# A change to a kernel

A Trainium2 kernel in Tile. Each change is traced through the code before it is run; then its result is given, and at the end why.

## The inputs

From the reference program:

~~~python
D_MODEL = 1024
BATCH = 1
SEQ = 512
DEPTH = 1
PLE_DIM = 256
MLA_HEADS = 8
MLA_NOPE_DIM = 64
MLA_ROPE_DIM = 32
MLA_V_DIM = 64
Q_LORA_RANK = 384
KV_LORA_RANK = 256
SB_HEADS = 8
SB_HEAD_DIM = 64
MLA_WIDTH = MLA_HEADS * MLA_V_DIM
SB_WIDTH = SB_HEADS * SB_HEAD_DIM
MIX_WIDTH = MLA_WIDTH + SB_WIDTH
IN_SPLITS = (Q_LORA_RANK,
             Q_LORA_RANK + KV_LORA_RANK,
             Q_LORA_RANK + KV_LORA_RANK + MLA_ROPE_DIM,
             Q_LORA_RANK + KV_LORA_RANK + MLA_ROPE_DIM + SB_WIDTH,
             Q_LORA_RANK + KV_LORA_RANK + MLA_ROPE_DIM + 2 * SB_WIDTH)
IN_COLS = Q_LORA_RANK + KV_LORA_RANK + MLA_ROPE_DIM + 3 * SB_WIDTH
ROPE_THETA = 10000.0
Q_BLOCK = 128
N_EXPERTS = 32
TOP_K = 4
D_FF = 1024
SWIGLU_LIMIT = 7.0
SWIGLU_ALPHA = 1.702
EXPERT_BLOCK = 128
RMS_EPS = 1e-6
MAX_POS_OFFSET = 4096
kernel_name = "hybrid_mla_stickbreak_moe_ple"
_drawn_inputs = setup_inputs
def setup_inputs(seed: int = 0) -> dict:
    key = jax.random.key(seed)
    ks = jax.random.split(key, 24)
    def nrm(k, shape, scale):
        return jax.random.normal(k, shape, jnp.float32) * scale
    def gain(k, shape):
        return 1.0 + 0.05 * jax.random.normal(k, shape, jnp.float32)
    offsets = jax.random.randint(ks[2], (BATCH, 1), 0, MAX_POS_OFFSET, dtype=jnp.int32)
    positions = offsets + jnp.arange(SEQ, dtype=jnp.int32)[None, :]
    return {
        'x': nrm(ks[0], (BATCH, SEQ, D_MODEL), 1.0),
        'p': nrm(ks[1], (DEPTH, BATCH, SEQ, PLE_DIM), 1.0),
        'positions': positions,
        'w_in': nrm(ks[3], (DEPTH, D_MODEL, IN_COLS), D_MODEL ** -0.5),
        'g_attn': gain(ks[4], (DEPTH, D_MODEL)),
        'g_cq': gain(ks[5], (DEPTH, Q_LORA_RANK)),
        'w_uq': nrm(ks[6], (DEPTH, Q_LORA_RANK, MLA_HEADS * (MLA_NOPE_DIM + MLA_ROPE_DIM)), Q_LORA_RANK ** -0.5),
        'g_ckv': gain(ks[7], (DEPTH, KV_LORA_RANK)),
        'w_ukv': nrm(ks[8], (DEPTH, KV_LORA_RANK, MLA_HEADS * (MLA_NOPE_DIM + MLA_V_DIM)), KV_LORA_RANK ** -0.5),
        'g_out_mla': gain(ks[9], (DEPTH, MLA_WIDTH)),
        'g_out_sb': gain(ks[10], (DEPTH, SB_WIDTH)),
        'w_o': nrm(ks[11], (DEPTH, MIX_WIDTH, D_MODEL), MIX_WIDTH ** -0.5),
        'g_moe': gain(ks[12], (DEPTH, D_MODEL)),
        'w_router': nrm(ks[13], (DEPTH, D_MODEL, N_EXPERTS), D_MODEL ** -0.5),
        'b_router': nrm(ks[14], (DEPTH, N_EXPERTS), 0.01),
        'w_gu': nrm(ks[15], (DEPTH, N_EXPERTS, D_MODEL, 2 * D_FF), D_MODEL ** -0.5),
        'b_gu': nrm(ks[16], (DEPTH, N_EXPERTS, 2 * D_FF), 0.01),
        'w_dn': nrm(ks[17], (DEPTH, N_EXPERTS, D_FF, D_MODEL), D_FF ** -0.5),
        'b_dn': nrm(ks[18], (DEPTH, N_EXPERTS, D_MODEL), 0.01),
        'g_ple': gain(ks[19], (DEPTH, D_MODEL)),
        'w_ple_gate': nrm(ks[20], (DEPTH, D_MODEL, D_MODEL), D_MODEL ** -0.5),
        'w_ple_proj': nrm(ks[21], (DEPTH, PLE_DIM, D_MODEL), PLE_DIM ** -0.5),
        'g_final': gain(ks[22], (D_MODEL,)),
    }
def setup_inputs(seed=0):
    import zlib
    import numpy as np
    out = dict(_drawn_inputs(seed))
    spreads = {}
    factors = {'b_router': 2.859, 'b_gu': 8.0, 'b_dn': 8.0, 'g_ple': 8.0}
    for name, (base, spread) in spreads.items():
        noise = np.random.default_rng([zlib.crc32(name.encode()), seed]).standard_normal(out[name].shape)
        drawn = base * np.exp(spread * noise) if base else spread * noise
        out[name] = __import__('jax').numpy.asarray(drawn.astype(out[name].dtype))
    for name, factor in factors.items():
        out[name] = (out[name] * factor).astype(out[name].dtype)
    return out
~~~

## The kernel

This version passes the check below. Parts that the changes do not touch are left out, as marked.

~~~python
import math
from contextlib import ExitStack
import concourse.bass as bass
import concourse.tile as tile
from concourse import mybir
from concourse.bass import ds
from concourse._compat import with_exitstack
F32 = mybir.dt.float32
F16 = mybir.dt.float16
BF16 = mybir.dt.bfloat16
I32 = mybir.dt.int32
U32 = mybir.dt.uint32
AF = mybir.ActivationFunctionType
OP = mybir.AluOpType
AX = mybir.AxisListType
PSUM = bass.MemoryType.PSUM
P = 128
D = 1024
SEQ = 512
NT = SEQ // P
KD = D // P
NE = 32
TOPK = 4
EPS = 1e-6
SW = 256.0
SX = 16.0
S = SW * SX
# ... lines 28 to 34 left out
RUNS = [(20, 21), (22, 23)]
# ... lines 36 to 39 left out
LAST = len(RUNS) - 1
@with_exitstack
def hybrid_layer(ctx: ExitStack, tc: tile.TileContext, x, p, positions, w_in, g_attn, g_cq, w_uq, g_ckv,
                 w_ukv, g_out_mla, g_out_sb, w_o, g_moe, w_router, b_router, w_gu, b_gu, w_dn, b_dn,
                 g_ple, w_ple_gate, w_ple_proj, g_final, out):
    nc = tc.nc
    V, A, G, PE, SY = nc.vector, nc.scalar, nc.gpsimd, nc.tensor, nc.sync
# ... lines 47 to 53 left out
    ring = ctx.enter_context(tc.tile_pool(name="ring", bufs=1))
    small = ctx.enter_context(tc.tile_pool(name="small", bufs=2))
    s8p = ctx.enter_context(tc.tile_pool(name="s8p", bufs=2, reuse_waits="tile"))
# ... lines 57 to 66 left out
    HL = ring.tile([P, 6, 4096], F16, name="hl")
    turn = {"raw": 0, "hl": 0}
    def raw16(s_, dt=F32):
        t = RAW[:, 2 * s_:2 * s_ + 2].rearrange("p a b -> p (a b)")
        return t if dt is F32 else t.bitcast(dt)
    def hl16(s_=None):
        if s_ is None:
            s_ = turn["hl"] % 2
            turn["hl"] += 1
        return HL[:, 2 * s_:2 * s_ + 2]
    def load(ap, kk, n):
        v = raw16(turn["raw"] % 2)[:, :kk * n].rearrange("p (k n) -> p k n", k=kk)
        turn["raw"] += 1
        if ap is not None:
            SY.dma_start(v, ap)
        return v
    def split_pieces(v, n):
        t = hl16()
        hv, lv = (t[:, q].rearrange("p (k n) -> p k n", k=v.shape[1]) for q in range(2))
        w = v.shape[2] // n
        for m in range(n):
            q = slice(m * w, (m + 1) * w)
            A.activation(hv[:, :, q], v[:, :, q], AF.Copy, scale=SW)
            V.scalar_tensor_tensor(lv[:, :, q], v[:, :, q], SW, hv[:, :, q], op0=OP.mult, op1=OP.subtract)
        return hv, lv
    def split_steps(v, scales, key):
        kk, n = v.shape[1], v.shape[2]
# ... lines 94 to 96 left out
        for k in range(kk):
            A.activation(hv[:, k], v[:, k], AF.Copy, scale=scales[:, k:k + 1])
            V.scalar_tensor_tensor(lv[:, k], v[:, k], scales[:, k:k + 1], hv[:, k], op0=OP.mult, op1=OP.subtract)
            yield 0.6 * n
    def split(v, scales=None):
        kk, n = v.shape[1], v.shape[2]
        t = hl16()
        hv, lv = (t[:, q, :kk * n].rearrange("p (k n) -> p k n", k=kk) for q in range(2))
        if scales is None:
            for k in range(0, kk, -(-kk // 2)):
                q = slice(k, min(kk, k + -(-kk // 2)))
                A.activation(hv[:, q], v[:, q], AF.Copy, scale=SW)
                V.scalar_tensor_tensor(lv[:, q], v[:, q], SW, hv[:, q], op0=OP.mult, op1=OP.subtract)
        else:
            for k in range(kk):
                A.activation(hv[:, k], v[:, k], AF.Copy, scale=scales[:, k:k + 1])
# ... lines 113 to 115 left out
    def kview(ap):
        return ap.rearrange("(k p) f -> p k f", p=P)
    acc = cst.tile([P, NT, D], F32, name="acc")
    xv = x.rearrange("(i p) d -> p i d", p=P)
    for i in range(NT):
        SY.dma_start(acc[:, i], xv[:, i])
    wiv = kview(w_in)
    r_qs = load(None, KD, 512)
    for m in range(4):
        SY.dma_start(r_qs[:, :, m * P:(m + 1) * P], wiv[:, :, 672 + m * P:672 + (m + 1) * P])
# ... lines 126 to 128 left out
    rows, jp, posr = t_[:48, :P], t_[:, P:2 * P], t_[:NT, 2 * P:3 * P]
    r0 = 0
    gcol = {}
    for name, g in (("attn", g_attn), ("cq", g_cq), ("ckv", g_ckv), ("om", g_out_mla), ("os", g_out_sb),
                    ("moe", g_moe), ("ple", g_ple)):
        n = g.shape[1] // P
        A.dma_start(rows[r0:r0 + n], g[0].rearrange("(k p) -> k p", p=P))
# ... lines 136 to 139 left out
    V.tensor_scalar(identf, jp, 0.0, None, op0=OP.is_equal)
# ... lines 141 to 145 left out
    V.tensor_scalar(cmask, jp, 0.0, NEG, op0=OP.is_gt, op1=OP.mult)
    smask = ap_.tile([P, P], BF16, name="smask")
    V.tensor_scalar(smask, jp, 0.0, NEG, op0=OP.is_le, op1=OP.mult)
# ... lines 149 to 154 left out
    before = cst.tile([P, P], F16, name="before")
    V.tensor_scalar(before, jp, 0.0, None, op0=OP.is_gt)
    slots = cst.tile([P, P], F16, name="slots")
    G.iota(slots, pattern=[[1, P]], base=-SHIFT, channel_multiplier=0, allow_small_or_imprecise_dtypes=True)
# ... lines 159 to 169 left out
    def rstd_of(ss, n, mul=1.0, name="rs"):
        w = ss.shape[1]
# ... lines 172 to 177 left out
    def hl(hi, lo, src, scale):
        A.activation(hi, src, AF.Copy, scale=scale)
        V.scalar_tensor_tensor(lo, src, scale, hi, op0=OP.mult, op1=OP.subtract)
    def mm3(ps, ah, al, bh, bl, first, last):
        PE.matmul(ps, ah, bh, start=first, stop=False, skip_group_check=True)
        PE.matmul(ps, ah, bl, start=False, stop=False, skip_group_check=True)
        PE.matmul(ps, al, bh, start=False, stop=last, skip_group_check=True)
# ... lines 185 to 189 left out
    PE.transpose(gps[:, :r0], rows[:r0], identf[:r0, :r0])
# ... lines 191 to 221 left out
    junk = cst.tile([P, D], BF16, name="junk")
    epsc = cst.tile([P, 1], F32, name="epsc")
    V.memset(epsc, EPS)
    xs2 = [s8p.tile([P, 2, D], F32, name="xs", tag="s8") for _ in range(2)]
    xs = [xs2[i // 2][:, i % 2] for i in range(NT)]
    for i in range(NT):
        ss = small.tile([P, 1], F32, name="ss", bufs=4)
        A.activation(junk, acc[:, i], AF.Square, accum_out=ss)
        sq_ = A.activation(ss, ss, AF.Sqrt, scale=1.0 / D, bias=epsc)
# ... lines 231 to 239 left out
        ps = mmp("xtp")
# ... lines 241 to 243 left out
    sqh = s8p.tile([P, 8, SEQ], F16, name="sqh", tag="s8")
    sql = s8p.tile([P, 8, SEQ], F16, name="sql", tag="s8")
    def sb_unit(w, off, m, scale):
        ps = mmp()
# ... lines 248 to 250 left out
        hl(sqh[:, off + m], sql[:, off + m], ps, scale / S)
    def tok_proj(ps, ah, al, w, c0, c1):
        kk = w[0].shape[1]
        for k in range(kk):
            mm3(ps, ah[:, k], al[:, k], w[0][:, k, c0:c1], w[1][:, k, c0:c1], k == 0, k == kk - 1)
    def tok_steps(ps, ah, al, w, c0, c1):
        kk = w[0].shape[1]
        for k in range(kk):
            mm3(ps, ah[:, k], al[:, k], w[0][:, k, c0:c1], w[1][:, k, c0:c1], k == 0, k == kk - 1)
            yield 1.26 * (c1 - c0)
    def tk(t, i):
        return t[:, :, i * P:(i + 1) * P]
    t_ = raw16(3, F16).rearrange("p (a b) -> p a b", b=512)
    vsh, vsl, cqh, cql = t_[:, :4], t_[:, 4:8], t_[:, 8:11], t_[:, 11:14]
    def vs_unit(i, w):
        ps = mmp()
        tok_proj(ps, tk(uTh, i), tk(uTl, i), w, 0, 512)
        hl(vsh[:, i], vsl[:, i], ps, SX / S)
# ... lines 269 to 273 left out
    def c_unit(i, w, n, nr, th, tl):
        ps = mmp()
        yield from tok_steps(ps[:, :n + nr], tk(uTh, i), tk(uTl, i), w, 0, n + nr)
# ... lines 277 to 279 left out
        A.activation(cs[:, :n], ps[:, :n], AF.Copy, scale=1.0 / S)
        A.activation(junk[:, :n], ps[:, :n], AF.Square, scale=1.0 / S, accum_out=ss)
        r = rstd_of(ss, n)
        V.tensor_scalar(cs[:, :n], cs[:, :n], r, None, op0=OP.mult)
        if nr:
            V.tensor_scalar(kr[:, i], ps[:, n:n + nr], 1.0 / S, None, op0=OP.mult)
            rope(kr[:, i:i + 1], i, 1)
        def rest():
# ... lines 288 to 290 left out
            hl(tk(th, i), tk(tl, i), tp[:, :n].rearrange("p (k t) -> p k t", t=P), SX)
        later[i, n] = rest
# ... lines 293 to 298 left out
        V.tensor_tensor(t1, x2, sb, op=OP.mult)
        V.tensor_tensor(t2, x1, sb, op=OP.mult)
        V.tensor_tensor(x1, x1, cb, op=OP.mult)
        V.tensor_tensor(x2, x2, cb, op=OP.mult)
        V.tensor_tensor(x1, x1, t1, op=OP.subtract)
        V.tensor_tensor(x2, x2, t2, op=OP.add)
    wrt = ap_.tile([P, KD, NE], F32, name="wrt")
    SY.dma_start(wrt, kview(w_router[0]))
    brt = ap_.tile([P, NE], F32, name="brt")
    SY.dma_start(brt, b_router.to_broadcast([P, NE]))
# ... lines 309 to 312 left out
    btab = rm.tile([64, 2 * D], F16, name="btab")
# ... lines 314 to 325 left out
        V.tensor_reduce(ecol, t96, axis=AX.X, op=OP.add)
        V.memset(permbd, 0.0)
        V.tensor_tensor(st256, identf[:64, 0:2], identf[:64, 32:34], op=OP.add)
        V.tensor_scalar(st256, st256, SW, None, op0=OP.mult)
        V.tensor_tensor(wrt, wrt, gc("moe").rearrange("p (k o) -> p k o", o=1).to_broadcast([P, KD, NE]), op=OP.mult)
        V.tensor_scalar(brt, brt, SX, None, op0=OP.mult)
    def bias_l():
        later["bgr"] = load(None, 1, 2 * D)[:, 0]
        for q in range(2):
            SY.dma_start(later["bgr"][q * 32:(q + 1) * 32], b_gu)
    def bias_w():
        b = later["bgr"]
        for c in range(0, 2 * D, 512):
            t = ap_.tile([P, 512], F16, name="bth", tag="t16h", bufs=T16)[32:64]
            A.activation(btab[0:32, c:c + 512], b[0:32, c:c + 512], AF.Copy, scale=SX)
            A.activation(t, b[32:64, c:c + 512], AF.Copy, scale=SX)
            V.scalar_tensor_tensor(btab[32:64, c:c + 512], b[32:64, c:c + 512], SX, t, op0=OP.mult, op1=OP.subtract)
            yield 300
# ... lines 344 to 354 left out
    def kv_unit(i):
        t = ap_.tile([P, 8, 96], F32, name="kt", tag="qkt", bufs=2)
        V.tensor_copy(t[:, :, 64:], kr[:, i:i + 1].to_broadcast([P, 8, 32]))
        for hg in range(2):
            ps = mmp()
            yield from tok_steps(ps, tk(ckh, i), tk(ckl, i), wq["kv"], hg * 512, (hg + 1) * 512)
            v = ps.rearrange("p (h c) -> p h c", h=4)
            A.activation(t[:, hg * 4:(hg + 1) * 4, :64], v[:, :, :64], AF.Copy, scale=1.0 / S)
            vh = vmh[:, i, hg * 256:(hg + 1) * 256].rearrange("p (h c) -> p h c", h=4)
            vl = vml[:, i, hg * 256:(hg + 1) * 256].rearrange("p (h c) -> p h c", h=4)
            hl(vh, vl, v[:, :, 64:], SX / S)
        later["k", i] = lambda: head_transposes(t, tk(kT[0][:96], i), tk(kT[1][:96], i))
    qT = [hl16(2)[:, q].rearrange("p (h t) -> p h t", h=8) for q in range(2)]
    def q_unit(i):
        t = ap_.tile([P, 8, 96], F32, name="qt", tag="qkt", bufs=2)
        for hg in range(2):
            ps = mmp()
            yield from tok_steps(ps[:, :384], tk(cqh, i), tk(cql, i), wq["q"], hg * 384, (hg + 1) * 384)
            A.activation(t[:, hg * 4:(hg + 1) * 4], ps[:, :384].rearrange("p (h c) -> p h c", h=4), AF.Copy,
                         scale=1.0 / S)
        rope(t[:, :, 64:], i, 8)
        later["q", i] = lambda: head_transposes(t, tk(qT[0][:96], i), tk(qT[1][:96], i))
# ... lines 377 to 379 left out
    def sb_stages(i, hs, o):
# ... lines 381 to 398 left out
        def soft():
# ... lines 400 to 402 left out
            A.activation(t, t, AF.Exp, scale=-1.0)
# ... lines 404 to 409 left out
        def sums():
            for n in range(len(hs)):
                for j in range(i + 1):
                    for jj in range(j, i + 1):
                        for s_ in st["s"]:
                            PE.matmul(blk(st["z"], n, j), ntri if jj == j else nones, blk(s_, n, jj), start=False,
                                      stop=jj == i, skip_group_check=True)
        def probs():
# ... lines 418 to 420 left out
            A.activation(ah[:, :w], t, AF.Copy, scale=1024.0)
# ... lines 422 to 429 left out
        return scores, soft, sums, probs, pv
    mla_scale = 96 ** -0.5
    def mla_stages(i, hs, o, rsum):
# ... lines 433 to 435 left out
        def scores():
            qh, ql = (tk(t_, i) for t_ in qT)
# ... lines 438 to 443 left out
        def soft():
# ... lines 445 to 450 left out
            for m, h in enumerate(hs):
                A.activation(pt[:, m * n:(m + 1) * n], ps[:, m * n:(m + 1) * n], AF.Exp, scale=sc,
# ... lines 453 to 457 left out
        def parts():
# ... lines 459 to 467 left out
        return scores, soft, transposes, parts, pv
    def units(i):
        g = {3: 1, 2: 1, 1: 2, 0: 4}[i]
        if g > 1:
            return [list(range(a + b, a + b + 2 * g, 2)) for b in range(0, 8, 2 * g) for a in range(2)]
# ... lines 473 to 475 left out
    def fill(ns):
        while dense and ns > 0:
            d = dense[0]
            if callable(d):
                dense.pop(0)
# ... lines 481 to 485 left out
            except StopIteration:
                dense.pop(0)
# ... lines 488 to 496 left out
    def group_out(i, g):
        ps = acco.pop((i, g))
        o = ap_.tile([P, 512], F32, name="o", tag="qkt", bufs=2)
        if g == 0:
            rsum = rs_t.pop(i)
# ... lines 502 to 506 left out
        else:
            A.activation(o, ps.rearrange("p h d -> p (h d)"), AF.Copy, scale=1.0 / (1024.0 * SX))
# ... lines 509 to 511 left out
        V.tensor_scalar(o, o, r, None, op0=OP.mult)
# ... lines 513 to 522 left out
    def wo_unit(i, n):
        ps = mmp()
        yield from tok_steps(ps, *mT[i], wq["o", n], 0, 512)
        V.scalar_tensor_tensor(acc[:, i, n * 512:(n + 1) * 512], ps, 1.0 / S, acc[:, i, n * 512:(n + 1) * 512],
                               op0=OP.mult, op1=OP.add)
    def route_half(i, q, st, last=False):
# ... lines 529 to 536 left out
        if q:
# ... lines 538 to 540 left out
            G.tensor_scalar(r, r, 1.0 / D, EPS, op0=OP.mult, op1=OP.add)
            G.tensor_tensor(r, r, mhalf[:, :1], op=OP.pow)
        else:
            A.activation(st[q], tp, AF.Copy)
# ... lines 545 to 547 left out
    def route(i):
        st = {}
        route_half(i, 0, st)
        yield 450
        route_half(i, 1, st)
        yield 450
        ps = mmp("lps")
# ... lines 555 to 557 left out
        yield 900
        top()
        yield 50
    def beside(main, side):
        for n, m in enumerate(c for g in main for c in g):
            yield m
            if n % 4 == 3 and side is not None:
# ... lines 565 to 567 left out
                else:
                    yield c
        if side is not None:
            yield from side
    def route_top(i, ps):
# ... lines 573 to 587 left out
        def rest():
# ... lines 589 to 593 left out
            A.activation(ex, lg, AF.Exp, scale=1.0 / SX, bias=nmx)
            V.tensor_tensor(ex, ex, M16[:, i], op=OP.mult)
            gs = small.tile([P, 1], F32, name="gs")
            V.tensor_reduce(gs, ex, axis=AX.X, op=OP.add)
            V.reciprocal(gs, gs)
            V.tensor_scalar(gs, gs, SX, None, op0=OP.mult)
            hl(X3[:, i, 0], X3[:, i, 1], ex, gs)
        return rest
    def u_parts(i, q):
        c = slice(q * 512, (q + 1) * 512)
        un = tmp32()
        V.scalar_tensor_tensor(un, acc[:, i, c], rmoe[:, i:i + 1], gmb[:, c], op0=OP.mult, op1=OP.mult)
        hl(uhl[0][:, i, c], uhl[1][:, i, c], un, SX)
    def run_ticks(ticks):
        n = len(ticks)
        for k in range(n + 2):
            now, ns, pre = ticks[k] if k < n else ([], FLUSH, None)
            prev = ticks[k - 1][0] if 0 < k <= n else []
            old = ticks[k - 2][0] if k >= 2 else []
            if pre is not None:
                pre()
            fill(ns / 2)
            for u, _ in now:
                u[0]()
            for u, _ in now:
                u[1]()
            fill(ns / 2)
            for u, _ in prev:
                u[2]()
            for u, _ in prev:
                u[3]()
            for u, end in old:
                u[4]()
                if end is not None:
                    end()
    later = {}
    def piece_cols(whole):
        return [c + 256 * h for c in ((0, 512, D, D + 512) if whole else (0, D, 512, D + 512)) for h in range(2)]
    def chunk_views(reg, whole=False):
        if isinstance(reg, int):
            gu, dn = w_gu[reg], w_dn[reg]
        else:
            gu = w_gu[ds(reg, 1)].rearrange("o d f -> (o d) f")
            dn = w_dn[ds(reg, 1)].rearrange("o d f -> (o d) f")
        gv, dv = kview(gu), kview(dn)
        r = []
        for c0 in piece_cols(whole):
            r.append(gv[:, :, c0:c0 + 256])
        for q in range(4):
# ... lines 643 to 654 stand in the diff
    def native(j):
        return j[0] != "t" and j[1] >= 12 - NATIVE[CAPS[j[0]]]
    def raw_slot(s_, ap):
        v = RAW[:, s_, :ap.shape[1] * ap.shape[2]].rearrange("p (a b) -> p a b", a=ap.shape[1])
        SY.dma_start(v, ap)
        return v
    def issue():
        nonlocal nld
        while rawfree and len(kept) < later.get("keep", 0):
            kept.append(rawfree.pop(0))
        while nld < len(jobs) and rawfree and (jobs[nld][0] in (0, 1) or "order" in later):
            s_, q = jobs[nld]
            if s_ not in views:
                views[s_] = chunk_views(s_ if s_ < 2 else SY.value_load(order[0:1, s_:s_ + 1], min_val=0,
                                                                       max_val=NE - 1), CAPS[s_] <= 64)
            f = rawfree.pop(0)
            raws[s_, q] = f, raw_slot(f, views[s_][q])
            nld += 1
    def split_p(v, t):
        pT = [t[:, q * D:(q + 1) * D].rearrange("p (k t) -> p k t", k=2) for q in range(2)]
        for k in range(2):
            ps = later["pg"]("ptp")
            for i in range(NT):
                PE.transpose(ps[:, i * P:(i + 1) * P], v[:, i, k * P:(k + 1) * P], identf)
            hl(pT[0][:, k], pT[1][:, k], ps, SX)
        return pT
# ... lines 681 to 687 stand in the diff
                    return
# ... lines 689 to 695 stand in the diff
                    hl(w[0], w[1], v, SW)
                    parts[j] = h, w
                rawfree.append(f)
            nsp += 1
            issue()
    def take(j):
        advance(jobs.index(j) + AHEAD)
        assert j in parts or native(j) and j in raws, j
        return parts[j] if j in parts else (None, raws[j][1])
    def done(j):
        if j in parts:
            hlfree.append(parts.pop(j)[0])
        else:
            rawfree.append(raws.pop(j)[0])
        issue()
    FLUSH = 2600
    w_qs = split_pieces(r_qs, 4)
    r_ks = load(wiv[:, :, 1184:1696], KD, 512)
    for m in range(4):
        sb_unit(w_qs, 0, m, 0.5)
    w_ks = split(r_ks)
    r_vs = load(wiv[:, :, 1696:2208], KD, 512)
    for m in range(4):
        sb_unit(w_ks, 4, m, 0.25)
    w_vs = split(r_vs)
    r_cq = load(wiv[:, :, 0:384], KD, 384)
    for i in range(NT):
        vs_unit(i, w_vs)
    w_cq = split(r_cq)
    r_ckv = load(wiv[:, :, 384:672], KD, 288)
    def ckv_w():
        later["w"] = split(r_ckv)
        later["r_uq"] = load(kview(w_uq), 3, 768)
    def ukv_w():
        wq["kv"] = split(later["r_ukv"], gc("ckv", gw))
    def uq_w():
        wq["q"] = split(later["r_uq"], gc("cq", gw))
    def ukv_l():
        later["r_ukv"] = load(kview(w_ukv), 2, 1024)
    def ckv_unit(i):
        yield from c_unit(i, later["w"], 256, 32, ckh, ckl)
    def call(*key):
        dense.append(lambda: later.pop(key)())
    for i in range(NT):
        dense.append(c_unit(i, w_cq, 384, 0, cqh, cql))
        if i == 1:
            dense.append(ckv_w)
# ... lines 743 to 762 left out
    def zipped(a, b, ns, end, pre=None):
        n = max(len(a), len(b))
        r = []
        for k in range(n):
            us = a[k * len(a) // n:(k + 1) * len(a) // n] + b[k * len(b) // n:(k + 1) * len(b) // n]
            us = [(u, None) for u in us]
            if k == n - 1:
                us[-1] = (us[-1][0], end)
            r.append((us, ns, None if k else pre))
        return r
    def wo_load(n):
        later["r_wo", n] = load(kview(w_o)[:, :, n * 512:(n + 1) * 512], KD, 512)
    def wo_split(n):
        yield from split_steps(later["r_wo", n], gw[:, gcol["om"][0]:gcol["om"][0] + 8], ("o", n))
    def first_end():
        rest1[3] = group_out(3, 1)
    def first_pre():
# ... lines 780 to 782 left out
        SY.dma_start(gmb[:, :D], g_moe[0:1].to_broadcast([P, D]))
# ... lines 784 to 794 left out
    def tile_end(i):
        rest0 = group_out(i, 0)
        fill(1e9)
        rest1.pop(i)()
        if i:
            rest1[i - 1] = group_out(i - 1, 1)
        if i == 3:
            dense.append(wo_split(1))
            dense.append(lambda: rawfree.extend(range(4)) or issue())
        if i == 1:
            dense.append(lambda: rawfree.extend((6, 7)) or issue())
            uhl.extend(s8p.tile([P, NT, D], F16, name=n_, tag="s8") for n_ in ("uh", "ul"))
        if i:
            dense.append(rest0)
            dense.append(beside([wo_unit(i, 0), wo_unit(i, 1)], routes.pop()))
            routes.append(route(i))
            if i == 1:
                dense.extend(lambda q=q: u_parts(3, q) for q in range(2))
        else:
            later["rest0"] = rest0
# ... lines 815 to 821 left out
    later.pop("rest0")()
    rawfree.extend((4, 5))
    hlfree.extend((4, 5))
    advance(1)
    st = {}
    dense.append(beside([wo_unit(0, 0)], routes.pop()))
    dense.extend(lambda q=q: u_parts(2, q) for q in range(2))
    dense.append(lambda: route_half(0, 0, st, True))
    dense.append(wo_unit(0, 1))
    dense.extend(lambda q=q: u_parts(1, q) for q in range(2))
    fill(1e9)
    route_half(0, 1, st, True)
    ps = pz.tile([P, 512], F32, name="lps", tag="s")
# ... lines 835 to 841 left out
    moe = ExitStack()
    mp = mk = moe.enter_context(tc.tile_pool(name="moe", bufs=1, reuse_waits="tile"))
    ph_ = moe.enter_context(tc.tile_pool(name="ph", bufs=4, space=PSUM, reuse_waits="tile"))
    py_ = moe.enter_context(tc.tile_pool(name="py", bufs=2, space=PSUM, reuse_waits="tile"))
    pg_ = moe.enter_context(tc.tile_pool(name="pg", bufs=2, space=PSUM, reuse_waits="tile"))
    uh, ul = uhl
    hlfree.extend(range(4))
    def pg(name="pg"):
        return pg_.tile([P, 512], F32, name=name, tag="pg")
    later["pg"] = pg
# ... lines 852 to 858 left out
    def sort_keys():
        M3 = mk.tile([P, NT, 3, NE], F16, name="M3")
        V.tensor_copy(M3, M16.rearrange("p i (o e) -> p i o e", o=1).to_broadcast([P, NT, 3, NE]))
        cps = pg()
# ... lines 863 to 875 left out
        V.tensor_scalar(gtm, krow, kcol, None, op0=OP.is_gt)
        V.tensor_reduce(rank, gtm, axis=AX.X, op=OP.add)
        V.tensor_scalar(perm1, slotf[:96, :NE], rank, None, op0=OP.is_equal)
        later["rank"] = rank
    def sort_order():
        sps = pg()
# ... lines 882 to 884 left out
        later["order"] = True
        V.tensor_copy(srt.rearrange("p a s -> p (a s)"), sps[:, :2 * NE])
    def sort_perms():
        rank = later["rank"]
# ... lines 889 to 892 left out
    def sort_cols():
        xps = pg_.tile([P, 1024], F16, name="xps", tag="pg")
# ... lines 895 to 897 left out
    def sort_perm():
        xs_ps = pg()
# ... lines 900 to 908 left out
    def over_blocks():
        caps = mk.tile([P, NE], F32, name="caps")
        s0 = 0
        while s0 < NE:
            s1 = s0
            while s1 < NE and CAPS[s1] == CAPS[s0]:
# ... lines 915 to 921 left out
        V.tensor_scalar(nb, over, 0.0, None, op0=OP.is_gt)
# ... lines 923 to 928 left out
        V.tensor_tensor_scan(cb, nb, zr, 0.0, op0=OP.add, op1=OP.add)
        V.tensor_copy(tot, cb[0:1, NE - 1:NE])
        bpos = mk.tile([P, 1], F32, name="bpos")
        V.tensor_scalar(tb, cb, pcol, None, op0=OP.is_le)
        V.tensor_reduce(bpos, tb, axis=AX.X, op=OP.add)
# ... lines 934 to 936 left out
        V.tensor_tensor(fs, cb, nb, op=OP.subtract)
# ... lines 938 to 941 left out
        V.tensor_tensor(tb, boh, fs, op=OP.mult)
        V.tensor_reduce(binfo[:, 2:3], tb, axis=AX.X, op=OP.add)
        V.scalar_tensor_tensor(binfo[:, 2:3], pcol, 128.0, binfo[:, 2:3], op0=OP.mult, op1=OP.add)
    def over_rows():
        bps = pg()
# ... lines 947 to 951 left out
    bdr = [mp.tile([P, 512], F32, name="bdr", tag="yh", bufs=4)[:64] for _ in range(2)]
# ... lines 953 to 955 left out
    bdh, bdl = (mp.tile([P, D], F16, name="bd", tag="yl", bufs=4)[:64] for _ in range(2))
# ... lines 957 to 959 left out
    def bias_down(tiles):
        for i in tiles:
            for n in range(2):
                ps = pg()
                for q, b_ in enumerate((bdh, bdl)):
                    PE.matmul(ps, XT[:64, i], b_[:, n * 512:(n + 1) * 512], start=q == 0, stop=q == 1)
                V.scalar_tensor_tensor(acc[:, i, n * 512:(n + 1) * 512], ps, 1.0 / S,
# ... lines 967 to 974 left out
    def gather(oh, gate, c, n=1, parts=True, mid=None):
        if parts:
# ... lines 977 to 979 left out
        for h in range(2 if parts else 1):
            us = (uhl[h],) if parts else uhl
            for q in range(2):
                ps = pg()
                for k in range(4):
                    for j, u_ in enumerate(us):
                        for i in range(NT):
                            PE.matmul(ps[:, k * c:(k + 1) * c], u_[:, i, (q * 4 + k) * P:(q * 4 + k + 1) * P],
                                      oh[:, i, :c], start=i == 0 and j == 0, stop=i == NT - 1 and j == len(us) - 1)
                A.activation((xT[:, h] if parts else xT)[:, q * 4:(q + 1) * 4, :c],
                             ps[:, :4 * c].rearrange("p (k c) -> p k c", k=4), AF.Copy, scale=1.0 if parts else SW)
            if mid is not None and not h:
                mid()
        ps = pg()
        for i in range(NT):
            PE.matmul(ps[:c, 0:2 * n], oh[:, i, :c], gate(i), start=i == 0, stop=i == NT - 1)
        gcl = mp.tile([P, 1], F32, name="gcl", bufs=2)
# ... lines 997 to 999 left out
        for a in range(n):
            r = slice(a * w, (a + 1) * w)
            V.tensor_tensor(gcl[r], t4[r, a:a + 1], t4[r, n + a:n + a + 1], op=OP.add)
        tp = pg_.tile([P, 1024], F16, name="ohT_ps", tag="pg")
        for i in range(NT):
            PE.transpose(tp[:c, i * P:(i + 1) * P], oh[:, i, :c], ident)
        ohT = mp.tile([P, SEQ], F16, name="ohT", bufs=5)
        A.activation(ohT[:c], tp[:c, :SEQ], AF.Copy)
        return xT, gcl, ohT
    def up(get, put, xT, x0, brow, qs, c):
        cols = piece_cols(len(qs) > 4)
        hs, n = [], len(qs) * c
        for a in range(2):
            ps = ph_.tile([P, 512], F32, name="hps", tag="ph")
            for m in range(len(qs)):
                q = qs[a * len(qs) // 2 + m // 2]
                if m % 2 == 0:
                    slot, w = get(q)
# ... lines 1018 to 1021 left out
                for k in range(KD):
                    if slot is None:
# ... lines 1024 to 1036 left out
        V.tensor_scalar(glu[:, :n], hs[0], 1.0 / S, 7.0, op0=OP.mult, op1=OP.min)
        A.activation(glu[:, :n], glu[:, :n], AF.Gelu_apprx_sigmoid)
        V.tensor_scalar(ln[:, :n], hs[1], 7.0 * S, -7.0 * S, op0=OP.min, op1=OP.max)
        V.scalar_tensor_tensor(ln[:, :n], ln[:, :n], S, glu[:, :n], op0=OP.add, op1=OP.mult)
        return ln[:, :n].rearrange("p (m c) -> p m c", c=c)
    def down(y, get, put, acts, c):
        split_acts = {}
        for q in range(4):
            slot, w = get(8 + q)
            j = q // 2
            if slot is not None and j not in split_acts:
                t = mp.tile([P, 2, 4, P], F16, name="acts", bufs=2)
                split_acts[j] = [t[:, b, :, :c] for b in range(2)]
                hl(*split_acts[j], acts[j], SX / S)
            for m in range(q % 2 * 2, q % 2 * 2 + 2):
                for n in range(2):
                    first, end = q == 0 and m == 0, q == 3 and m == 3
                    cols = slice(n * 512, (n + 1) * 512)
                    if slot is None:
# ... lines 1056 to 1061 left out
    def down2(y, get, put, acts):
        for q in range(4):
            ws = [get(e, 8 + q)[1] for e in range(2)]
            for m in range(2):
                for n in range(2):
                    for e in range(2):
                        PE.matmul(y[n][e * 64:(e + 1) * 64], acts[e][:, 2 * q + m], ws[e][:, m, n * 512:(n + 1) * 512],
                                  start=q + m == 0, stop=q + m == 4, skip_group_check=True)
            for e in range(2):
                put(e, 8 + q)
    def y_out(y, gcl, c):
        yh = mp.tile([P, D], F16, name="yh", tag="yh", bufs=4)
        yl = mp.tile([P, D], F16, name="yl", tag="yl", bufs=4)
        for n in range(2):
            s_ = slice(n * 512, (n + 1) * 512)
            A.activation(yh[:c, s_], y[n][:c], AF.Copy, scale=gcl[:c])
            V.scalar_tensor_tensor(yl[:c, s_], y[n][:c], gcl[:c], yh[:c, s_], op0=OP.mult, op1=OP.subtract)
        return yh, yl
    def combine(group):
        last = len(group) - 1
        for i in range(NT):
            for n in range(2):
                ps = pg()
                for e, (yh, yl, ohT, c) in enumerate(group):
                    for q, y_ in enumerate((yh, yl)):
                        PE.matmul(ps, ohT[:c, i * P:(i + 1) * P], y_[:c, n * 512:(n + 1) * 512],
                                  start=e == 0 and q == 0, stop=e == last and q == 1)
                V.scalar_tensor_tensor(acc[:, i, n * 512:(n + 1) * 512], ps, 1.0 / SX,
                                       acc[:, i, n * 512:(n + 1) * 512], op0=OP.mult, op1=OP.add)
                yield 1
    sums = []
    def step(n=1):
        while sums and n:
            if next(sums[0], 0) == 0:
                sums.pop(0)
            else:
                n -= 1
    def over_count():
        later["over"] = nc.values_load(tot[0:1, 0:1], min_val=0, max_val=MAXBLK)
    def overflow():
        with tc.For_i(0, later["over"], 1) as b:
            vs = chunk_views(SY.value_load(bint[0:1, 1, ds(b, 1)], min_val=0, max_val=NE - 1))
            rp = V.value_load(bint[0:1, 0, ds(b, 1)], min_val=0, max_val=NE - 1)
            xc = mp.tile([P, NT, 1], F32, name="xc")
            V.tensor_copy(xc, XP[:, :, ds(rp, 1)])
            st = mp.tile([P, 1], F32, name="st")
            V.tensor_copy(st, bstart[:, ds(b, 1)])
            V.tensor_scalar(xc, xc, st, None, op0=OP.subtract)
            gt = mp.tile([P, NT, 2], F16, name="gt")
            for q in range(2):
                V.tensor_copy(gt[:, :, q:q + 1], XS[:, :, q, ds(rp, 1)])
# ... lines 1113 to 1129 stand in the diff
        oh = onehots(pos[:, :, s_:s_ + n], n * CAPS[s_], n)
        if between is not None:
            between()
        return gather(oh, lambda i: X_[:, i, 0:2, s_:s_ + n], n * CAPS[s_], n, mid=mid)
# ... lines 1134 to 1162 stand in the diff
        A.activation(junk, acc[:, i], AF.Square, accum_out=ss)
        r = rstd_of(ss, D)
        ri = mp.tile([P, 1], F32, name="ri", bufs=2)
        V.tensor_scalar(ri, r, S, None, op0=OP.mult)
        V.reciprocal(ri, ri)
        hh = mp.tile([P, D], F16, name="hh", tag="yh", bufs=4)
        hw = mp.tile([P, D], F16, name="hw", tag="yl", bufs=4)
        for n in range(2):
            c = slice(n * 512, (n + 1) * 512)
            t = mp.tile([P, 512], F32, name="hs", tag="acts", bufs=2)
            V.scalar_tensor_tensor(t, acc[:, i, c], r, gpb[:, c], op0=OP.mult, op1=OP.mult)
            hl(hh[:, c], hw[:, c], t, SX)
        return ri, hh, hw
    def gate_turn(i, hh, hw):
        for b, t in enumerate((hh, hw)):
            ps = pg_.tile([P, 1024], F16, name="htp", tag="pg")
            for k in range(KD):
                PE.transpose(ps[:, k * P:(k + 1) * P], t[:, k * P:(k + 1) * P], ident)
            o = gts[i % 2][:, b].rearrange("p k t -> p (k t)")
            if b:
                V.tensor_copy(o, ps)
# ... lines 1184 to 1192 stand in the diff
            ri = nx[0]
            if i + 1 < NT:
                nx = gate_norm(i + 1)
# ... lines 1196 to 1202 stand in the diff
                        if k % 4 == 3:
                            yield 1
                A.activation(part[i][:, n * 512:(n + 1) * 512], ps, AF.Copy, scale=ri)
                if not n and i + 1 < NT:
                    gate_turn(i + 1, *nx[1:])
    def late_turn(y, gcl, new):
        ys = [mp.tile([P, 512], F32, name="ys", tag="glu", bufs=2) for _ in range(2)]
        yT = mp.tile([P, 2, KD, P], F16, name="yT", tag="xT", bufs=2)
        for n in range(2):
            V.scalar_tensor_tensor(ys[n], y[n], gcl, gpb[:, n * 512:(n + 1) * 512], op0=OP.mult, op1=OP.mult)
        rows = y_out(y, gcl, P)
        for q in range(2):
            ps = new()
            for k in range(4):
                PE.transpose(ps[:, k * P:(k + 1) * P], ys[q][:, k * P:(k + 1) * P], identf)
            hl(yT[:, 0, q * 4:(q + 1) * 4], yT[:, 1, q * 4:(q + 1) * 4], ps.rearrange("p (k t) -> p k t", k=4), 1.0)
        return rows, yT
# ... lines 1220 to 1230 stand in the diff
    def late_sum(i, n, z, ohT, new):
        c = slice(n * 512, (n + 1) * 512)
        ps = new()
        for q in range(2):
            PE.matmul(ps, ohT[:, i * P:(i + 1) * P], z[q][:, c], start=q == 0, stop=q == 1)
        V.scalar_tensor_tensor(part[i][:, c], ps, 1.0 / SX, part[i][:, c], op0=OP.mult, op1=OP.add)
    extra = {(LAST - 1, 1): [places], (0, 0): [sort_perms], (0, 1): [sort_cols], (0, 2): [sort_perm, bias_parts],
             (0, 3): [over_blocks], (3, 0): [over_count], (1, 0): [over_rows, lambda: bias_down((0, 1))], (1, 1): [lambda: bias_down((2, 3))]}
    group = []
    nxt = prep(RUNS[0], lambda: (sort_keys(), advance(1)), lambda: (sort_order(), issue()))
    at(0, 0)
    for ns_, us in enumerate(RUNS):
        c = CAPS[us[0]]
        xT, gcl, ohT = nxt
        if ns_ == LAST - 2:
# ... lines 1246 to 1256 stand in the diff
        def get(e, q):
            return take((us[e], q))
        def put(e, q):
            done((us[e], q))
        for j in range(2):
            if len(us) > 1:
                acts.append(up(lambda q: get(j, q), lambda q: put(j, q), xT, j * c, perm[:, us[j]:us[j] + 1], range(8), c))
            else:
                acts.append(up(lambda q: get(0, q), lambda q: put(0, q), xT, 0, perm[:, us[0]:us[0] + 1],
                               range(4 * j, 4 * j + 4), c))
            at(ns_, j + 1)
        if ns_ + 1 < len(RUNS):
            nxt = prep(RUNS[ns_ + 1])
        y = [py_.tile([P, 512], F32, name="y", tag="py") for _ in range(2)]
        if ns_ == LAST:
            step(99)
        if len(us) > 1:
            down2(y, get, put, acts)
        else:
            down(y, lambda q: get(0, q), lambda q: put(0, q), acts, c)
        at(ns_, 3)
        if ns_ == LAST:
            break
        group.append(y_out(y, gcl, c * len(us)) + (ohT, c * len(us)))
        if len(group) == GROUP or ns_ + 3 >= len(RUNS):
            step(99)
            sums.append(combine(group))
            group = []
        at(ns_ + 1, 0)
# ... lines 1286 to 1295 stand in the diff
        A.activation(junk, acc[:, i], AF.Square, accum_out=ss)
# ... lines 1297 to 1311 stand in the diff
        gate_rest(i, 0)
    for i in range(NT):
        gate_rest(i, 1)
        G.tensor_tensor(fs[:, i, 0:1], fs[:, i, 0:1], fs[:, i, 1:2], op=OP.add)
        r = rstd_of(fs[:, i, 0:1], D)
        for n in range(2):
            c = slice(n * 512, (n + 1) * 512)
            V.scalar_tensor_tensor(acc[:, i, c], acc[:, i, c], r, gfb[:, c], op0=OP.mult, op1=OP.mult)
            SY.dma_start(ov[:, i, c], acc[:, i, c])
    moe.close()
_INS = ['x', 'p', 'positions', 'w_in', 'g_attn', 'g_cq', 'w_uq', 'g_ckv', 'w_ukv', 'g_out_mla', 'g_out_sb', 'w_o',
        'g_moe', 'w_router', 'b_router', 'w_gu', 'b_gu', 'w_dn', 'b_dn', 'g_ple', 'w_ple_gate', 'w_ple_proj',
        'g_final']
_OUTS = [((1, 512, 1024), 'float32')]
def kernel(**inputs):
    import numpy as _np
    import concourse.bacc as _bacc
    import concourse.tile as _tile
    from concourse import mybir as _mybir
    from concourse.bass_utils import run_bass_kernel_spmd as _run
    nc = _bacc.Bacc("TRN2", target_bir_lowering=False, num_devices=1)
    arrays, args = {}, []
    for name in _INS:
        a = _np.ascontiguousarray(inputs[name])
        arrays[f"in_{name}_dram"] = a
        args.append(nc.dram_tensor(f"in_{name}_dram", a.shape, _mybir.dt.from_np(a.dtype), kind="ExternalInput").ap())
    for i, (shape, dtype) in enumerate(_OUTS):
        dt = _mybir.dt.from_np(_np.dtype(dtype))
        args.append(nc.dram_tensor(f"out_{i}_dram", shape, dt, kind="ExternalOutput").ap())
    with _tile.TileContext(nc) as tc:
        hybrid_layer(tc, *args)
    r = _run(nc, [arrays], core_ids=[0])
    got = tuple(r.results[0][f"out_{i}_dram"] for i in range(len(_OUTS)))
    return got[0]
~~~

## The check

Each version is built for the chip and then run in the instruction-level simulator with its race detector on. The run must end, and the outputs must be finite and agree with the reference within bounds. A version can fail by a data race, a semaphore race, a deadlock, NaN or inf, wrong values, a read of memory that it has not written, or a refusal by the build. The simulator fills memory that was never written with NaN and refuses most reads of bytes that still belong to an earlier tile. Tile gives a tile its slot at its first write; tiles of one tag take their slots in the order in which the code first writes them, while other ready work may be reordered; a deadlock over slots is found when the kernel is built. The race detector takes semaphore waits and drains, with what follows from them, as order. Queue order serves between TensorE's matmuls and transposes, except in the row-tile case below; on another engine it does not order a compute instruction's write after an earlier compute instruction's read, whatever the distance. It also counts as data races, when nothing orders them, two engines on one PSUM bank and 32-partition quadrant, reads included; two matmuls from different row tiles of one tiling mode into one bank and quadrant; and two Pool instructions in which different Q7 cores both read or both write the same 16 partitions, the cores being counted from each operand's start partition. A wait on an engine's compute instruction covers its earlier compute instructions. Most reads of SBUF or PSUM bytes last written under another tensor's name are refused, padding included.

## Change 1, to the kernel above

~~~diff
--- before.py
+++ after.py
@@ -643,12 +643,16 @@
             r.append(dv[:, 2 * q:2 * q + 2])
         return r
     wpv = kview(w_ple_gate[0])
-    views = {"t": [kview(w_ple_proj[0]), p.rearrange("(i p) d -> p i d", p=P)]
-             + [wpv[:, :, n * 256:(n + 1) * 256] for n in range(4)]}
+    views = {"t": [wpv[:, :, n * 256:(n + 1) * 256] for n in range(4)]
+             + [kview(w_ple_proj[0]), p.rearrange("(i p) d -> p i d", p=P)]}
     jobs = []
     for n_, us in enumerate(RUNS):
-        jobs += {LAST - 1: [("t", 0), ("t", 1)], LAST: [("t", q) for q in range(2, 6)]}.get(n_, [])
-        jobs += [(s_, q) for s_ in us for q in range(8)] + [(s_, q) for q in range(8, 12) for s_ in us]
+        if n_ == LAST:
+            jobs += [("t", q) for q in range(4)]
+        jobs += [(s_, q) for s_ in us for q in range(8)]
+        if n_ == LAST:
+            jobs += [("t", q) for q in range(4, 6)]
+        jobs += [(s_, q) for q in range(8, 12) for s_ in us]
     rawfree, hlfree, raws, parts, kept = [], [], {}, {}, []
     nld, nsp = 0, 0
     order = rm.tile([1, NE], I32, name="order")
@@ -681,7 +685,7 @@
     def advance(upto):
         nonlocal nsp
         issue()
-        while nsp <= min(upto, later.get("limit", len(jobs) - 1)):
+        while nsp <= min(upto, len(jobs) - 1):
             j = jobs[nsp]
             if not native(j):
                 if j not in raws or not hlfree:
@@ -689,7 +693,7 @@
                 f, v = raws.pop(j)
                 h = hlfree.pop(0)
                 t = HL[:, h]
-                if j == ("t", 1):
+                if j == ("t", 5):
                     parts[j] = h, split_p(v, t)
                 else:
                     w = [t[:, q * 2048:(q + 1) * 2048].rearrange("p (a b) -> p a b", a=v.shape[1]) for q in range(2)]
@@ -1113,17 +1117,15 @@
             br = mp.tile([64, 1], F16, name="br")
             V.tensor_copy(br, perm256[:, ds(rp, 1)])
             xT, gcl, ohT = gather(onehots(xc, P), lambda i: gt[:, i], P, parts=False)
+            slot = rawfree[:4]
             def get(q):
-                v = HL[:, hlfree[q % len(hlfree)]].bitcast(F32).rearrange("p (a b) -> p a b", a=vs[q].shape[1])
-                SY.dma_start(v, vs[q])
-                return None, v
+                return None, raw_slot(slot[q % len(slot)], vs[q])
             def put(q):
                 pass
             acts = [up(get, put, xT, 0, br, range(4 * j, 4 * j + 4), P) for j in range(2)]
             y = [py_.tile([P, 512], F32, name="y", tag="py") for _ in range(2)]
             down(y, get, put, acts, P)
-            for _ in combine([y_out(y, gcl, P) + (ohT, P)]):
-                pass
+            late(y, gcl, ohT)
     def prep(us, between=None, mid=None):
         n, s_ = len(us), us[0]
         pos, X_ = (posf, X3) if s_ < 2 else (XP, XS)
@@ -1134,29 +1136,18 @@
     def at(ns_, k):
         for f in extra.pop((ns_, k), ()):
             f()
-    def proj():
-        wp, (pTh, pTl) = take(("t", 0))[1], take(("t", 1))[1]
-        for i in range(NT):
-            for n in range(2):
-                ps = pg()
-                tok_proj(ps, tk(pTh, i), tk(pTl, i), wp, n * 512, (n + 1) * 512)
-                A.activation(pp_[i][:, n * 512:(n + 1) * 512], ps, AF.Copy, scale=1.0 / S)
-                yield 1
-        done(("t", 0))
-        done(("t", 1))
     def places():
         assert len(kept) == 4
         a, b, c, d = (RAW[:, f] for f in kept)
         for t in (a, b):
-            pp_.extend(t[:, q * D:(q + 1) * D] for q in range(2))
+            part.extend(t[:, q * D:(q + 1) * D] for q in range(2))
         nonlocal gpb, gfb
         gpb, gfb = c[:, :D], c[:, D:]
         SY.dma_start(gpb, g_ple[0:1].to_broadcast([P, D]))
         SY.dma_start(gfb, g_final.rearrange("(o d) -> o d", o=1).to_broadcast([P, D]))
         gts.extend(d.bitcast(F16)[:, q * 2048:(q + 1) * 2048].rearrange("p (b k t) -> p b k t", b=2, k=KD)
                    for q in range(2))
-        sums.append(proj())
-    pp_, gts, part = [], [], []
+    gts, part = [], []
     gpb = gfb = None
     def gate_norm(i):
         ss = small.tile([P, 1], F32, name="ss", bufs=4)
@@ -1184,9 +1175,6 @@
             else:
                 A.activation(o, ps, AF.Copy)
     def gate_part():
-        for q in range(2):
-            t = s8p.tile([P, 2, D], F32, name="part", tag="s8")
-            part.extend(t[:, a] for a in range(2))
         nx = gate_norm(0)
         gate_turn(0, *nx[1:])
         for i in range(NT):
@@ -1196,7 +1184,7 @@
             for n in range(2):
                 ps = pg()
                 for h in range(2):
-                    w = parts["t", 2 + 2 * n + h][1]
+                    w = parts["t", 2 * n + h][1]
                     for k in range(KD):
                         mm3(ps[:, h * 256:(h + 1) * 256], gts[i % 2][:, 0, k], gts[i % 2][:, 1, k], w[0][:, k], w[1][:, k],
                             k == 0, k == KD - 1)
@@ -1220,11 +1208,9 @@
     def late_product(n, yT, z, new):
         ps = new()
         for h in range(2):
-            w = parts["t", 2 + 2 * n + h][1]
+            w = parts["t", 2 * n + h][1]
             for k in range(KD):
                 mm3(ps[:, h * 256:(h + 1) * 256], yT[:, 0, k], yT[:, 1, k], w[0][:, k], w[1][:, k], k == 0, k == KD - 1)
-                if k % 4 == 3:
-                    yield 1
         hl(*(t[:, n * 512:(n + 1) * 512] for t in z), ps, 1.0 / SW)
     def late_z():
         return [mp.tile([P, D], F16, name="z" + t[1], tag=t, bufs=4) for t in ("yh", "yl")]
@@ -1246,11 +1232,8 @@
             later["keep"] = 2
         if ns_ == LAST - 1:
             later["keep"] = 4
-            later["limit"] = jobs.index(("t", 5))
         if ns_ == LAST:
             step(99)
-            overflow()
-            later.pop("limit")
             sums.append(gate_part())
         perm = st256 if us[0] < 2 else perm256
         acts = []
@@ -1286,10 +1269,18 @@
     assert not extra
     def hps():
         return ph_.tile([P, 512], F32, name="hps", tag="ph")
-    rows, yT = late_turn(y, gcl, hps)
-    z = late_z()
-    list(late_product(0, yT, z, hps))
-    list(combine([rows + (ohT, P)]))
+    def late(y, gcl, ohT):
+        rows, yT = late_turn(y, gcl, hps)
+        z = late_z()
+        late_product(0, yT, z, hps)
+        for _ in combine([rows + (ohT, P)]):
+            pass
+        late_product(1, yT, z, hps)
+        for i in range(NT):
+            for n in range(2):
+                late_sum(i, n, z, ohT, hps)
+    late(y, gcl, ohT)
+    overflow()
     rf = []
     for i in range(NT):
         ss = small.tile([P, 1], F32, name="ss", bufs=4)
@@ -1297,15 +1288,16 @@
         rf.append(mp.tile([P, 1], F32, name="rf", bufs=NT))
         G.tensor_scalar(rf[i], ss, 1.0 / D, EPS, op0=OP.mult, op1=OP.add)
         G.tensor_tensor(rf[i], rf[i], mhalf[:, :1], op=OP.pow)
-    list(late_product(1, yT, z, hps))
     ov = out.rearrange("(i p) d -> p i d", p=P)
     fs = mp.tile([P, NT, 2], F32, name="fs")
+    wp, pT = (parts["t", q][1] for q in (4, 5))
     def gate_rest(i, n):
         c = slice(n * 512, (n + 1) * 512)
-        late_sum(i, n, z, ohT, hps)
         g, h = part[i][:, c], acc[:, i, c]
+        ps = hps()
+        tok_proj(ps, tk(pT[0], i), tk(pT[1], i), wp, n * 512, (n + 1) * 512)
         A.activation(g, g, AF.Sigmoid, scale=rf[i])
-        V.tensor_tensor(g, g, pp_[i][:, c], op=OP.mult)
+        V.scalar_tensor_tensor(g, ps, 1.0 / S, g, op0=OP.mult, op1=OP.mult)
         V.tensor_tensor(h, h, g, op=OP.add)
         A.activation(junk[:, :512], h, AF.Square, accum_out=fs[:, i, n:n + 1])
     for i in range(NT):
~~~

### Trace

1. The diff, hunk by hunk.
 - `views["t"]`: the gate weight moves to q 0..3, the projection to q 4, `p` to q 5.
 - `jobs`: LAST-1 loses its "t" jobs. LAST gets t0..t3 first, then pieces 0..7, then t4 and t5, then pieces 8..11.
 - `advance`: the `limit` goes, and `split_p` is chosen for ("t", 5).
 - `overflow`: weights land in `raw_slot(slot[q % len(slot)], ...)`, RAW instead of HL. It ends with `late(y, gcl, ohT)`.
 - `proj` and `pp_` go. `part` now lives in kept RAW slots a and b, no longer in tag "s8".
 - `gate_part` and `late_product`: index `2 * n + h`. `late_product` loses its yields.
 - LAST: neither `overflow()` nor `limit`.
 - Tail: `late` is defined and called, then `overflow()`, then `rf`. `gate_rest` does the projection in an "ph" bank and multiplies from PSUM.

2. Index check. The list is four `wpv` slices, `kview(w_ple_proj[0])`, then `p`. For n=0,h=0 the gate reads t0; n=0,h=1 t1; n=1,h=1 t3. Each piece has shape [P, 8, 256], 2048 elements, which suits `t[:, q * 2048:(q + 1) * 2048]`. t4 is [P, 2, 1024], also 2048. t5 is [P, 4, 256], and `split_p` writes two [P, 2, 512] F16 halves. Every index meets its own tensor.

3. HL slots. Six are freed to the MoE phase: (4, 5) and `range(4)`. t0..t3 take four and are never given back; before, t2..t5 held four likewise. Could t4 and t5 starve pieces 0..7 of LAST? `advance` goes in job order, so t4 comes up only after all those pieces were split, and `if j not in raws or not hlfree:` returns until a slot is free. Once pieces 0..7 are done, two slots remain and t4, t5 take them: six of six held. Then pieces 8..11 must be native. For a pair, `down2` takes `get(e, 8 + q)[1]` and multiplies it whole, so those pieces are native already. `RUNS` after line 35 and `NATIVE` are left out; a single LAST run with split down pieces would not fit, but no printed line shows one, and `late_turn` with full P rows agrees with a pair of 64.

4. Are the parts there when read? The first `take` in LAST is for (us[0], 0), whose index lies behind t0..t3, so by then `advance` has run through those four: each split appends its raw slot and `issue()` loads the next. `gate_part` then finds `parts["t", 0]` to `parts["t", 3]`. For t4 and t5, `take((us[0], 8))` has an index behind both, with 0..7 done and the HL slots free. So `wp, pT = (parts["t", q][1] for q in (4, 5))` finds both, and no `done` releases them.

5. RAW slots. Eight are handed out: 0..3, 6 and 7, 4 and 5. `kept` reaches four in LAST-1, as `places` asserts: two slots taken in LAST-2 and two more from the pieces of the first `up`; `issue` serves `kept` before loads. After the last `put`, no job remains, so `rawfree` holds the other four and `slot = rawfree[:4]` has length 4. q=0 uses slot[0], q=5 slot[1], q=11 slot[3]. Do they overlap `part`, `gpb`, `gfb` or `gts`? Those lie in `RAW[:, f] for f in kept`, popped from `rawfree`; disjoint. The second use of slot[0] (q=4) is a DMA over bytes that TensorE read for q=0. That WAR is in one tracked tile, so Tile places the wait. The element count 2048 matches the view.

6. Lifetime of `uh` and `ul`. `overflow` gathers with `us = ... uhl` and now runs last. Formerly two "s8" tiles named part took their slots (bufs=2) after overflow. Those allocations are deleted, so the bytes still belong to uh and ul when the loop reads them. `XP`, `XS`, `perm256`, `bint` and `bstart` gain no later tile in the changed lines.

7. Who writes `part` before `late_sum` reads it? `A.activation(part[i][:, n * 512:(n + 1) * 512], ps, AF.Copy, scale=ri)` for i 0..3 and n 0..1 covers all eight halves. `step(99)` before `down` drives it: 4*2*2*2 = 32 yields, below 99. `places` fills the list in LAST-1, before that.

8. Arithmetic. `gate_part` yields (acc*gpb)@W without the last run and without overflow. `late` adds the product of y*gcl*gpb through `ohT` with 1/SX, and `combine` adds y to acc. The map is linear up to `rf`, which is computed after `overflow()`. So is each overflow block counted once in acc and once in part? `late` does `combine` once, products n=0 and n=1, and eight sums: yes. `ps` in `gate_rest` carries SX*SW = S, and `1.0 / S` removes it.

9. Pool tags in the loop. "yh" and "yl" have 4 slots; one trip needs rows and z, two each. "xT" has 2: the gather's xT and yT. "glu" has 2: the two `up` calls, then two `ys`, the earlier ones released by then. "py" has 2 and "ph" 4; `hps` results are read at once. Main-path rows and z have their last readers before the loop. No tile waits for a later one.

10. `split_p` takes "pg" banks (2); suppose it were traced while `gate_part` holds one `ps` open across a yield. Can the second ptp tile wait on that open bank? Slots come from a free pool at first write; the first ptp tile frees its bank after its `hl`, whose instructions wait on nothing in the open group. The second takes that one. It advances.

11. Engine legality. `V.scalar_tensor_tensor(g, ps, 1.0 / S, g, ...)` has one PSUM input; the Trainium skill's PSUM page allows VectorE at most one tensor input from there. The ScalarE and VectorE reads of one bank in `hl(..., ps, 1.0 / SW)` are serialised by Tile's bank tracker. In `late_product` two groups share a bank, and the second `start=True` clears only bits, as the PSUM page states; columns 0..255 are complete by then.

12. Python scope. `late` is bound before `overflow()` is called, so the closure resolves. `late_product` without yield is called plainly. No printed reference to `pp_` or `limit` remains. With a zero trip count, all that follows (`part`, `acc`, `rf`, `pT`) was written outside the loop.

13. Weighing: no fault follows on the printed lines. The riskiest new access is the overflow DMA into RAW beside `part` and `gpb`, closed by `kept.append(rawfree.pop(0))`, with uh and ul kept alive by the deleted "part" tiles. What stays open is the hidden `NATIVE` and `RUNS`. The forecast is that it passes.

Verdict before the run: it passes the check (chance of passing: 83 in 100).

### Result

The version passed the check.

## Why change 1 passed

A near version deadlocked:

~~~text
DeadlockException: Deadlock detected!
Tile ri_22244 (needed by I-22245, InstTensorScalarPtr from kernel.py::1165) is waiting for a slot of tag 'ri' (without tag= or offset=, a tile's tag is its name) of pool 'moe' (bufs=2); all of that tag's slots are held by ri_21846, ri_21884.
Tile part_21839 (needed by I-22052, InstActivation from kernel.py::1204) is waiting for a slot of tag 's8' of pool 's8p' (bufs=2); all of that tag's slots are held by uh_3472, ul_3473.
Tile pg_22257 (needed by I-22258, InstMatmult from kernel.py::182) is waiting for a slot of tag 'pg' (without tag= or offset=, a tile's tag is its name) of pool 'pg' (bufs=2); all of that tag's slots are held by pg_21897, pg_22073.
[cut]
~~~

From that version to this one (the hunks that bear on the fault; 6 others are left out):

~~~diff
--- before.py
+++ after.py
@@ -1134,19 +1137,9 @@
         for f in extra.pop((ns_, k), ()):
             f()
-    def proj():
-        wp, (pTh, pTl) = take(("t", 0))[1], take(("t", 1))[1]
-        for i in range(NT):
-            for n in range(2):
-                ps = pg()
-                tok_proj(ps, tk(pTh, i), tk(pTl, i), wp, n * 512, (n + 1) * 512)
-                A.activation(pp_[i][:, n * 512:(n + 1) * 512], ps, AF.Copy, scale=1.0 / S)
-                yield 1
-        done(("t", 0))
-        done(("t", 1))
     def places():
         assert len(kept) == 4
         a, b, c, d = (RAW[:, f] for f in kept)
         for t in (a, b):
-            pp_.extend(t[:, q * D:(q + 1) * D] for q in range(2))
+            part.extend(t[:, q * D:(q + 1) * D] for q in range(2))
         nonlocal gpb, gfb
         gpb, gfb = c[:, :D], c[:, D:]
@@ -1184,7 +1176,4 @@
                 A.activation(o, ps, AF.Copy)
     def gate_part():
-        for q in range(2):
-            t = s8p.tile([P, 2, D], F32, name="part", tag="s8")
-            part.extend(t[:, a] for a in range(2))
         nx = gate_norm(0)
         gate_turn(0, *nx[1:])
@@ -1302,9 +1291,12 @@
     ov = out.rearrange("(i p) d -> p i d", p=P)
     fs = mp.tile([P, NT, 2], F32, name="fs")
+    wp, pT = (parts["t", q][1] for q in (4, 5))
     def gate_rest(i, n):
         c = slice(n * 512, (n + 1) * 512)
         g, h = part[i][:, c], acc[:, i, c]
+        ps = hps()
+        tok_proj(ps, tk(pT[0], i), tk(pT[1], i), wp, n * 512, (n + 1) * 512)
         A.activation(g, g, AF.Sigmoid, scale=rf[i])
-        V.tensor_tensor(g, g, pp_[i][:, c], op=OP.mult)
+        V.scalar_tensor_tensor(g, ps, 1.0 / S, g, op0=OP.mult, op1=OP.mult)
         V.tensor_tensor(h, h, g, op=OP.add)
         A.activation(junk[:, :512], h, AF.Square, accum_out=fs[:, i, n:n + 1])
~~~

The weakest place is the life of `uh` and `ul`. `overflow()` now runs after the last run, and its `gather(..., parts=False)` reads both through `us = ... uhl`. They fill both slots of tag "s8". Once they are written, nothing that the loop's reads come behind may first write another "s8" tile. The line that keeps this right is `part.extend(t[:, q * D:(q + 1) * D] for q in range(2))` in `places`: the gate sums now lie in kept RAW slots, and `gate_part` no longer allocates from `s8p`.

The near version still had `t = s8p.tile([P, 2, D], F32, name="part", tag="s8")`. Its message names it: `part_21839` waits for tag 's8', held by `uh_3472` and `ul_3473`. Their release waits for the later overflow reads, which come behind work that needs `part`. The full 'pg' and 'ri' tags are likely consequences: evacuation into `part` is blocked, so banks stay held and the next norm stalls.

RAW had room because `pp_` is gone; `gate_rest` forms the projection in its own bank and multiplies from `ps`. That a tile gets its slot at its first write comes from the check's text; that the slot is freed only after the last reader is not stated there, but it fits the message, which shows both slots still held. The near version yielded no program, so nothing of it reaches a chip.

The trace in hindsight. The forecast was right. Step 6 decided it: "Those allocations are deleted, so the bytes still belong to uh and ul". It put the danger as lost bytes; the near run shows that it appears as a slot deadlock while building. Step 13 ranked the RAW DMA first, though it names the "s8" lifetime beside it.

The recounts hold: eight RAW slots, four of them kept; six HL slots; 32 yields from `gate_part`; q=11 in slot[3].

Steps 3 to 5 leaned on left-out lines (`NATIVE`, `CAPS`, `AHEAD`, the rest of `RUNS`), and step 3 said so of `NATIVE` and `RUNS`. The pass settles those doubts for this build.

To carry over. When a late reader, such as an overflow loop, is moved behind other work, list the tiles it reads and check that nothing that its reads come behind first writes another tile of the same tag, where that tag's slots are all held by those tiles.
